# Start-up loading and the first RMS norm rearranged over the engines, and the last feed-forward up-projection of each quarter reordered

A Trainium2 kernel in raw Bass, reviewed for correctness before it was run.

## The reference

~~~python
import jax
import jax.numpy as jnp
from jax import lax
import numpy as np
D_MODEL = 2048
BATCH = 1
SEQ = 256
DEPTH = 2
N_EVEN = (DEPTH + 1) // 2
N_ODD = DEPTH // 2
FOX_HEADS = 8
FOX_HEAD_DIM = 128
FOX_WIDTH = FOX_HEADS * FOX_HEAD_DIM
Q_BLOCK = 128
RWKV_HEAD_DIM = 64
RWKV_WIDTH = D_MODEL - FOX_WIDTH
RWKV_HEADS = RWKV_WIDTH // RWKV_HEAD_DIM
DECAY_RANK = 96
ICLR_RANK = 96
GATE_RANK = 256
GN_EPS = 64e-5
FOX_COLS = 3 * FOX_WIDTH + FOX_HEADS
RWKV_COLS = 3 * RWKV_WIDTH + DECAY_RANK + ICLR_RANK + GATE_RANK
IN_COLS = FOX_COLS + RWKV_COLS
POOL_WINDOWS = (2, 4, 8, 16)
POOL_GROUPS = len(POOL_WINDOWS)
POOL_GROUP_DIM = D_MODEL // POOL_GROUPS
D_FF = 5632
CONV_WIDTH = 3
RMS_EPS = 1e-6
kernel_name = 'fox_rwkv7_pool_hybrid'
def rmsnorm(x, g):
    xf = x.astype(jnp.float32)
    y = xf * lax.rsqrt(jnp.mean(xf * xf, axis=-1, keepdims=True) + RMS_EPS)
    return (y * g.astype(jnp.float32)).astype(x.dtype)
def token_shift(x):
    return jnp.pad(x, ((0, 0), (1, 0), (0, 0)))[:, :-1]
def forgetting_attention(q, k, v, log_f):
    B, S, H, Dh = q.shape
    nb = S // Q_BLOCK
    c = jnp.cumsum(log_f, axis=1)
    c_keys = c.transpose(0, 2, 1)
    q_blocks = q.reshape(B, nb, Q_BLOCK, H, Dh).transpose(1, 0, 3, 2, 4)
    c_blocks = c.reshape(B, nb, Q_BLOCK, H).transpose(1, 0, 3, 2)
    k_pos = jnp.arange(S)
    scale = Dh ** -0.5
    def one_block(args):
        i, q_i, c_i = args
        s = jnp.einsum('bhqd,bkhd->bhqk', q_i, k, preferred_element_type=jnp.float32) * scale
        s = s + (c_i[..., :, None] - c_keys[..., None, :])
        q_pos = i * Q_BLOCK + jnp.arange(Q_BLOCK)
        causal = k_pos[None, :] <= q_pos[:, None]
        s = jnp.where(causal, s, -jnp.inf)
        p = jax.nn.softmax(s, axis=-1)
        return jnp.einsum('bhqk,bkhd->bqhd', p.astype(v.dtype), v)
    out = lax.map(one_block, (jnp.arange(nb), q_blocks, c_blocks))
    return out.transpose(1, 0, 2, 3, 4).reshape(B, S, H * Dh)
def rwkv7_scan(r, log_w, k, v, a, kk):
    B, S, H, N = r.shape
    def step(state, inp):
        r_t, lw_t, k_t, v_t, a_t, kk_t = inp
        s_kk = jnp.einsum('bhvk,bhk->bhv', state, kk_t)
        state = (state * jnp.exp(lw_t)[:, :, None, :]
                 - s_kk[..., None] * (kk_t * a_t)[:, :, None, :]
                 + v_t[..., None] * k_t[:, :, None, :])
        y_t = jnp.einsum('bhvk,bhk->bhv', state, r_t)
        return state, y_t
    xs = tuple(t.transpose(1, 0, 2, 3) for t in (r, log_w, k, v, a, kk))
    state0 = jnp.zeros((B, H, N, N), jnp.float32)
    _, y = lax.scan(step, state0, xs)
    return y.transpose(1, 0, 2, 3)
def fox_rwkv_layer(x, norm_g, w_in, b_f, shift_mu, w0, w_decay_up, a0, w_iclr_up,
                   w_gate_up, k_k, k_a, r_k, gn_w, gn_b, w_out):
    B, S, _ = x.shape
    f32 = jnp.float32
    h = rmsnorm(x, norm_g)
    p = h @ w_in
    fa = p[..., :FOX_COLS]
    rw = p[..., FOX_COLS:].astype(f32)
    q, k, v, f_logit = jnp.split(fa, [FOX_WIDTH, 2 * FOX_WIDTH, 3 * FOX_WIDTH], axis=-1)
    log_f = jax.nn.log_sigmoid(f_logit.astype(f32) + b_f.astype(f32))
    hs = (B, S, FOX_HEADS, FOX_HEAD_DIM)
    o_a = forgetting_attention(q.reshape(hs), k.reshape(hs), v.reshape(hs), log_f)
    rw = rw + (token_shift(rw) - rw) * shift_mu.astype(f32)
    r, kb, vb, wd, ad, gd = jnp.split(
        rw, [RWKV_WIDTH, 2 * RWKV_WIDTH, 3 * RWKV_WIDTH,
             3 * RWKV_WIDTH + DECAY_RANK, 3 * RWKV_WIDTH + DECAY_RANK + ICLR_RANK], axis=-1)
    log_w = -jnp.exp(-jax.nn.softplus(-(w0.astype(f32) + jnp.tanh(wd) @ w_decay_up.astype(f32))) - 0.5)
    a = jax.nn.sigmoid(a0.astype(f32) + ad @ w_iclr_up.astype(f32))
    g = jax.nn.sigmoid(gd) @ w_gate_up.astype(f32)
    hr = (B, S, RWKV_HEADS, RWKV_HEAD_DIM)
    kk = (kb * k_k.astype(f32)).reshape(hr)
    kk = kk / jnp.maximum(jnp.sqrt(jnp.sum(kk * kk, axis=-1, keepdims=True)), 1e-12)
    kb = kb * (1.0 + (a - 1.0) * k_a.astype(f32))
    r_h, k_h, v_h = r.reshape(hr), kb.reshape(hr), vb.reshape(hr)
    y = rwkv7_scan(r_h, log_w.reshape(hr), k_h, v_h, a.reshape(hr), kk)
    mu = jnp.mean(y, axis=-1, keepdims=True)
    var = jnp.mean(jnp.square(y - mu), axis=-1, keepdims=True)
    y = ((y - mu) * lax.rsqrt(var + GN_EPS) * gn_w.astype(f32).reshape(RWKV_HEADS, RWKV_HEAD_DIM)
         + gn_b.astype(f32).reshape(RWKV_HEADS, RWKV_HEAD_DIM))
    y = y + jnp.sum(r_h * k_h * r_k.astype(f32), axis=-1, keepdims=True) * v_h
    o_b = (y.reshape(B, S, RWKV_WIDTH) * g).astype(x.dtype)
    mixed = jnp.concatenate([o_a.astype(x.dtype), o_b], axis=-1)
    return x + mixed @ w_out
def pool_layer(x, norm_g, w_pool, pool_scale):
    B, S, D = x.shape
    h = rmsnorm(x, norm_g).astype(jnp.float32).reshape(B, S, POOL_GROUPS, POOL_GROUP_DIM)
    cs = jnp.pad(jnp.cumsum(h, axis=1), ((0, 0), (1, 0), (0, 0), (0, 0)))
    t = jnp.arange(S)
    win = jnp.array(POOL_WINDOWS, dtype=jnp.int32)
    lo = jnp.maximum(t[:, None] + 1 - win[None, :], 0)
    grp = jnp.arange(POOL_GROUPS)[None, :]
    window_sum = cs[:, 1:] - cs[:, lo, grp]
    count = jnp.minimum(t[:, None] + 1, win[None, :]).astype(jnp.float32)
    pooled = window_sum / count[None, :, :, None] - h
    y = jnp.einsum('bsgc,gcd->bsgd', pooled.astype(x.dtype), w_pool).reshape(B, S, D)
    return x + y * pool_scale
def conv_ffn(x, norm_g, w_up, conv_w, conv_b, w_down):
    h = rmsnorm(x, norm_g)
    u = h @ w_up
    C = u.shape[-1]
    u = lax.conv_general_dilated(
        u, conv_w[:, None, :].astype(u.dtype), window_strides=(1,),
        padding=[(CONV_WIDTH - 1, 0)], dimension_numbers=('NWC', 'WIO', 'NWC'),
        feature_group_count=C) + conv_b
    gate, val = jnp.split(u, 2, axis=-1)
    return x + (jax.nn.silu(gate) * val) @ w_down
def setup_inputs(seed: int = 0) -> dict:
    key = jax.random.key(seed)
    ks = iter(jax.random.split(key, 32))
    f32 = jnp.float32
    def nrm(shape, scale):
        return jax.random.normal(next(ks), shape, f32) * scale
    def uni(shape, lo, hi):
        return jax.random.uniform(next(ks), shape, f32, lo, hi)
    E, O, L, D = N_EVEN, N_ODD, DEPTH, D_MODEL
    return {
        'x': nrm((BATCH, SEQ, D), 1.0),
        'mix_norm': 1.0 + nrm((E, D), 0.02),
        'w_in': nrm((E, D, IN_COLS), D ** -0.5),
        'b_f': uni((E, FOX_HEADS), 1.0, 6.0),
        'shift_mu': uni((E, RWKV_COLS), 0.0, 1.0),
        'w0': uni((E, RWKV_WIDTH), -6.0, -1.0),
        'w_decay_up': nrm((E, DECAY_RANK, RWKV_WIDTH), 0.1 * DECAY_RANK ** -0.5),
        'a0': nrm((E, RWKV_WIDTH), 0.1),
        'w_iclr_up': nrm((E, ICLR_RANK, RWKV_WIDTH), ICLR_RANK ** -0.5),
        'w_gate_up': nrm((E, GATE_RANK, RWKV_WIDTH), GATE_RANK ** -0.5),
        'k_k': 0.85 + nrm((E, RWKV_WIDTH), 0.02),
        'k_a': 1.0 + nrm((E, RWKV_WIDTH), 0.02),
        'r_k': nrm((E, RWKV_HEADS, RWKV_HEAD_DIM), 0.1),
        'gn_w': 1.0 + nrm((E, RWKV_WIDTH), 0.02),
        'gn_b': nrm((E, RWKV_WIDTH), 0.02),
        'w_out': nrm((E, D, D), D ** -0.5),
        'pool_norm': 1.0 + nrm((O, D), 0.02),
        'w_pool': nrm((O, POOL_GROUPS, POOL_GROUP_DIM, POOL_GROUP_DIM), POOL_GROUP_DIM ** -0.5),
        'pool_scale': uni((O, D), 0.5, 1.0),
        'ffn_norm': 1.0 + nrm((L, D), 0.02),
        'w_ffn_up': nrm((L, D, 2 * D_FF), D ** -0.5),
        'conv_w': nrm((L, CONV_WIDTH, 2 * D_FF), CONV_WIDTH ** -0.5),
        'conv_b': nrm((L, 2 * D_FF), 0.02),
        'w_ffn_down': nrm((L, D_FF, D), D_FF ** -0.5),
        'final_norm': 1.0 + nrm((D,), 0.02),
    }
def reference(x, mix_norm, w_in, b_f, shift_mu, w0, w_decay_up, a0, w_iclr_up, w_gate_up,
              k_k, k_a, r_k, gn_w, gn_b, w_out, pool_norm, w_pool, pool_scale,
              ffn_norm, w_ffn_up, conv_w, conv_b, w_ffn_down, final_norm):
    e = 0
    o = 0
    for layer in range(DEPTH):
        if layer % 2 == 0:
            x = fox_rwkv_layer(x, mix_norm[e], w_in[e], b_f[e], shift_mu[e], w0[e],
                               w_decay_up[e], a0[e], w_iclr_up[e], w_gate_up[e],
                               k_k[e], k_a[e], r_k[e], gn_w[e], gn_b[e], w_out[e])
            e += 1
        else:
            x = pool_layer(x, pool_norm[o], w_pool[o], pool_scale[o])
            o += 1
        x = conv_ffn(x, ffn_norm[layer], w_ffn_up[layer], conv_w[layer], conv_b[layer],
                     w_ffn_down[layer])
    return rmsnorm(x, final_norm)
_drawn_inputs = setup_inputs
def setup_inputs(seed=0):
    import zlib
    import numpy as np
    out = dict(_drawn_inputs(seed))
    spreads = {}
    factors = {'mix_norm': 3.088,
     'w_decay_up': 37.473,
     'a0': 3.545,
     'k_k': 64.0,
     'k_a': 6.352,
     'gn_w': 51.752,
     'gn_b': 59.472,
     'pool_norm': 46.256,
     'ffn_norm': 11.438,
     'conv_b': 11.661,
     'final_norm': 8.057}
    for name, (base, spread) in spreads.items():
        noise = np.random.default_rng([zlib.crc32(name.encode()), seed]).standard_normal(out[name].shape)
        drawn = base * np.exp(spread * noise) if base else spread * noise
        out[name] = jnp.asarray(drawn.astype(out[name].dtype))
    for name, factor in factors.items():
        out[name] = (out[name] * factor).astype(out[name].dtype)
    return out
~~~

## The kernel before

This version passed the check below.

Parts that the change does not touch are left out, as marked.

~~~python
from contextlib import ExitStack, contextmanager
import concourse.bass as bass
from concourse import mybir
F32 = mybir.dt.float32
F32R = mybir.dt.float32r
U8 = mybir.dt.uint8
ALU = mybir.AluOpType
ACT = mybir.ActivationFunctionType
AX = mybir.AxisListType
P = 128
T = 256
D = 2048
DC = D // P
HEADS = 8
PAIRS = 8
LORA = 96
D_FF = 5632
QUARTERS = 4
FC = D_FF // P // QUARTERS
RMS_EPS = 1e-6
GN_EPS = 64e-5
EXP_HALF = 0.6065306597126334
ATT_SCALE = P ** -0.5
SLOTS = 4
UA = 8 * P
UB = FC * P
LEVELS = 6
MU_R, MU_K, MU_V, W0, A0, K_K, K_A, R_K, GN_W, GN_B = range(10)
ONE_LOW, ONE_UP, IDENT, HEAD_BLOCKS, CAUSAL, MASKS = 6, 7, 8, 9, 10, 11
TILES = 6
G_LOW, G_IN, G_OUT = 2, PAIRS * TILES // 2, DC // 2
G_UP, G_DOWN, G_POOL = FC, DC // SLOTS, 2
G_QUARTER = G_UP + G_DOWN
FIRST_IN = G_LOW
FIRST_OUT = FIRST_IN + G_IN
FIRST_FFN0 = FIRST_OUT + G_OUT
FIRST_POOL = FIRST_FFN0 + QUARTERS * G_QUARTER
FIRST_FFN1 = FIRST_POOL + G_POOL
FIRST_FFN = (FIRST_FFN0, FIRST_FFN1)
R_QUARTER = 2 * G_UP + 4 * G_DOWN
R_POOL = 2 * FIRST_FFN0 + QUARTERS * R_QUARTER
R_FFN = (2 * FIRST_FFN0, R_POOL + DC)
class Chain:
    def __init__(self, eng, sem):
        self.eng, self.sem, self.base, self.k = eng, sem, 0, 0
    def link(self, ins):
        self.k += 1
        ins.then_inc(self.sem, 1)
        self.eng.wait_ge(self.sem, self.base + self.k)
    def mark(self, ins):
        self.k += 1
        ins.then_inc(self.sem, 1)
        return self.base + self.k
    def done(self, count):
        self.eng.wait_ge(self.sem, count)
    @contextmanager
    def loop(self, count, per, start=0):
# ... lines 58 to 62 left out
        self.base, self.k = base + per * (count - start), 0
def chunk(t, c, lo=0, hi=T):
    return t[:, bass.ds(c, 1), lo:hi].rearrange("p o t -> p (o t)")
def trunk(nc, x_in, gains, wa, wb, mix_p, mu0, b_f, lora, conv_p, pool_p, mats, inv_count, out):
    with ExitStack() as ctx:
        def sb(name, shape, dt=F32):
            return ctx.enter_context(nc.sbuf_tensor(name, shape, dt))
        def sem(name):
            return ctx.enter_context(nc.semaphore(name))
# ... lines 72 to 99 left out
        def shared(name, shape, dt=F32):
            return scope.enter_context(nc.sbuf_tensor(name, shape, dt))
# ... lines 102 to 137 left out
        scope.close()
        u_t = sb("u_t", [P, 4, T])
        invc = sb("invc", [P, 4, T])
        win = sb("win", [P, 2, 16 + T])
        win_b = sb("win_b", [P, 2, 16 + T])
        sq_by = sb("sq_by", [P, 2, T])
        acc = [ctx.enter_context(nc.psum_tensor(f"acc{b}", [P, 512], F32)) for b in range(2)]
        aux = ctx.enter_context(nc.psum_tensor("aux", [P, 6, 512], F32))
        params_landed = sem("params_landed")
        x_landed = sem("x_landed")
        w_landed = [sem(f"w_landed{s}") for s in range(SLOTS)]
        names = {}
        def S(name):
            if name not in names:
                names[name] = sem(name)
            return names[name]
        hi_ready, lo_ready, units_done = S("hi_ready"), S("lo_ready"), S("units_done")
        acc_free = S("acc_free")
        x_done = S("x_chunks_final")
        def mat_b(k, n):
            return mat[:, k:k + 1, :].to_broadcast([P, n, P])
        block = ctx.enter_context(nc.Block())
        @block.sync
        def _(sp):
            sp.dma_start(x[:], x_in).then_inc(x_landed, 16)
            sp.dma_start(gain[:], gains).then_inc(params_landed, 16)
            for s in range(SLOTS):
                sp.dma_start(w_raw[:, s, 0:UA], wa[s]).then_inc(w_landed[s], 16)
            for dst, src in ((mixp, mix_p), (mu_low, mu0), (bf, b_f), (mat, mats), (convp, conv_p),
                             (poolp, pool_p)):
                sp.dma_start(dst[:], src).then_inc(params_landed, 16)
            def load(w, first, g, n, cols):
                with sp.Fori(0, n) as i:
                    for s in range(SLOTS):
                        sp.wait_ge(lo_ready, 4 * i + (4 * g + s - 3))
                        src = w[bass.ds(4 * i + (4 * first + s), 1)].rearrange("o p c -> (o p) c")
                        sp.dma_start(w_raw[:, s, 0:cols], src).then_inc(w_landed[s], 16)
            load(wa, 1, 1, FIRST_FFN0 - 1, UA)
            sp.wait_ge(S("mixed_ready"), PAIRS + HEADS)
            sp.dma_start(invc[:], inv_count).then_inc(S("counts_landed"), 16)
            g, a, b = FIRST_FFN0, FIRST_FFN0, 0
            for layer in range(2):
                for q in range(QUARTERS):
                    load(wa, a, g, G_UP, UA)
                    load(wb, b, g + G_UP, G_DOWN, UB)
                    g, a, b = g + G_QUARTER, a + G_UP, b + G_DOWN
                if layer == 0:
                    load(wa, a, g, G_POOL, UA)
                    g, a = g + G_POOL, a + G_POOL
            for c in range(0, DC, 4):
                sp.wait_ge(S("out_ready"), c + 4)
                sp.dma_start(out[:, c:c + 4], x[:, c:c + 4]).then_inc(S("out_stored"), 16)
            sp.wait_ge(S("out_stored"), 16 * DC // 4)
        @block.gpsimd
        def _(pool):
            consts = S("consts_ready")
            for t, v in ((ones, 1.0), (e_pad, 0.0), (cum, 0.0), (akr, 0.0),
                         (abr, 0.0), (al, 0.0), (forget_sel, 0.0)):
                nc.gpsimd.memset(t[:], v).then_inc(consts, 1)
            pool.wait_ge(consts, N_CONSTS)
            def norm(n, k):
                if k:
                    pool.wait_ge(S("square_sum_ps"), n)
                nc.gpsimd.memset(ssum[:], 0.0).then_inc(S("sum_cleared"), 1)
                pool.wait_ge(S("sum_cleared"), k + 1)
                with pool.Fori(0, DC) as c:
                    pool.wait_ge(x_done, c + (DC * (n - 1) + 1))
                    nc.gpsimd.tensor_tensor(sq[:], chunk(x, c), chunk(x, c), ALU.mult).then_inc(S("squared"), 1)
                    pool.wait_ge(S("squared"), c + (DC * k + 1))
                    nc.gpsimd.tensor_tensor(ssum[:], ssum[:], sq[:], ALU.add).then_inc(S("summed"), 1)
                    pool.wait_ge(S("summed"), c + (DC * k + 1))
            with pool.Fori(0, PAIRS) as j:
                pool.wait_ge(S("al_masked"), 2 * j + 2)
                for lv in range(LEVELS):
                    if lv:
                        pool.wait_ge(S("w1_ps"), LEVELS * j + lv)
                    nc.gpsimd.tensor_tensor(off[:], al[:], mat_b(lv, 4), ALU.mult).then_inc(S("off_ready"), 1)
            norm(1, 0)
            norm(2, 1)
            own = Chain(pool, S("pool_own"))
            own.link(nc.gpsimd.memset(win_b[:, :, 0:16], 0.0))
            pool.wait_ge(S("pads_ready"), 1)
            pool.wait_ge(S("counts_landed"), 16)
            for c in range(DC // 2, DC):
                pool.wait_ge(acc_free, R_POOL + c - DC // 2 + 3)
                windows(nc.gpsimd, own, c, c // 4, win_b, pooled, invc)
                pool.sem_inc(S("pooled_ready"), 1)
            norm(4, 2)
        @block.scalar
        def _(act):
            def hi(g, s, cols):
                act.wait_ge(w_landed[s], 16 * g + 32)
                act.wait_ge(units_done, 4 * g + (s + 1))
                nc.scalar.activation(w_hi[:, s, 0:cols], w_raw[:, s, 0:cols], ACT.Identity).then_inc(hi_ready, 1)
            def tile(g, e, cols):
                hi(g, 2 * e, cols)
                hi(g, 2 * e + 1, cols)
            def root(n):
                act.wait_ge(S("mean_square_ready"), n + 1)
                nc.scalar.activation(ms[:], ms[:], ACT.Sqrt).then_inc(S("rms_ready"), 1)
            def next_h(which, c, n):
                act.wait_ge(x_done, n)
                nc.scalar.activation(chunk(h, c), chunk(x, c), ACT.Identity,
                                     scale=gain[:, which, bass.ds(c, 1)]).then_inc(S("h_hi_ready"), 1)
            def squares(c, k):
                if k > 1:
                    act.wait_ge(S("square_added"), k - 1 if k <= DC else k - 2)
                nc.scalar.activation(sq_by[:, c % 2], x[:, c], ACT.Square).then_inc(S("act_squared"), 1)
            act.dma_start(lora_w[:], lora[0, :, 0:2]).then_inc(S("lora_landed"), 16)
            act.dma_start(gate_w[:], lora[0, :, 2:4]).then_inc(S("gate_landed"), 16)
            act.wait_ge(x_landed, 16)
            act.wait_ge(params_landed, 16 * N_PARAMS)
            for s in range(SLOTS):
                act.wait_ge(w_landed[s], 16)
                nc.scalar.activation(w_hi[:, s, 0:UA], w_raw[:, s, 0:UA], ACT.Identity).then_inc(hi_ready, 1)
            for c in range(DC):
                nc.scalar.activation(h[:, c, 0:T], x[:, c], ACT.Identity,
                                     scale=gain[:, 0, c:c + 1]).then_inc(S("h_hi_ready"), 1)
                squares(c, c)
            root(0)
            for g in range(G_LOW):
                for e in range(2):
                    tile(g, e, UA)
            act.wait_ge(S("low_shifted"), 1)
            nc.scalar.activation(low[0:LORA, 1], low[0:LORA, 1], ACT.Tanh).then_inc(S("low_tanh"), 1)
            nc.scalar.activation(low[:, 2:4], low[:, 2:4], ACT.Tanh, scale=0.5).then_inc(S("low_tanh"), 1)
            act.wait_ge(S("forget_abs"), 1)
            fg = forget[LORA:LORA + HEADS, 1]
            nc.scalar.activation(fg, fg, ACT.Exp, scale=-1.0).then_inc(S("forget_exp"), 1)
            act.wait_ge(S("forget_exp"), 1)
            nc.scalar.activation(fg, fg, ACT.Ln, bias=ones[LORA:LORA + HEADS, 0:1]).then_inc(S("forget_ln"), 1)
            def unit_hi(i, u):
                hi(TILES // 2 * i + (FIRST_IN + u // SLOTS), u % SLOTS, UA)
            def low_rank(i):
                par = lambda k: mixp[:, bass.ds(i, 1), k]
                act.wait_ge(S("lora_ps"), i + 1)
                act.dma_start(lora_w[:], lora[bass.ds(i + 1, 1), :, 0:2].rearrange("o p a b -> (o p) a b")) \
                    .then_inc(S("lora_landed"), 16)
                nc.scalar.activation(iclr[:], aux[:, 4, 0:T], ACT.Tanh, scale=0.5, bias=par(A0))
                nc.scalar.activation(log_w[:], aux[:, 4, T:2 * T], ACT.Tanh, scale=0.5, bias=par(W0)) \
                    .then_inc(S("lora_read"), 1)
            def decays(i):
# ... lines 280 to 290 left out
            def copy_ru(j, k):
                act.wait_ge(S("ru_ps"), 4 * j + (k + 1))
                nc.scalar.activation(ru[:, k % 2], aux[:, 0, 0:P], ACT.Identity).then_inc(S("ru_ready"), 1)
            def body(i, mix, load):
                j = i - 1
# ... lines 296 to 316 left out
                if mix:
                    act.wait_ge(S("fox_turned_ps"), j + 1)
                    nc.scalar.activation(prob_t, aux[:, 4, 0:3 * P], ACT.Identity)
                    nc.scalar.activation(v_tok, aux[:, 5, 0:T], ACT.Identity).then_inc(S("fox_turned"), 1)
                    copy_w1(j, 3)
                if load:
# ... lines 323 to 346 left out
                if mix:
                    act.wait_ge(S("y_ps"), j + 1)
                    nc.scalar.activation(y[:], aux[:, 3, 0:T], ACT.Identity).then_inc(S("y_ready"), 1)
                    act.wait_ge(S("gate_ps"), j + 1)
                    act.dma_start(gate_w[:], lora[bass.ds(j + 1, 1), :, 2:4].rearrange("o p a b -> (o p) a b")) \
                        .then_inc(S("gate_landed"), 16)
                    nc.scalar.activation(gate[:], aux[:, 3, 0:T], ACT.Identity).then_inc(S("gate_read"), 1)
                    act.wait_ge(S("y_centred"), j + 1)
                    nc.scalar.activation(y_sq[:], y[:], ACT.Square).then_inc(S("y_squared"), 1)
                if load:
                    unit_hi(i, 10)
# ... lines 358 to 377 left out
            act.wait_ge(S("gate_landed"), 16 * (PAIRS + 1))
            with act.Fori(0, PAIRS + HEADS) as c:
                nc.scalar.activation(chunk(act_in, c), chunk(mixed, c), ACT.Identity).then_inc(S("mixed_hi_ready"), 1)
            def out_group(i, cols=UA):
                for e in range(2):
                    tile(i + FIRST_OUT, e, cols)
                    next_h(2, 2 * i + e, 2 * i + (e + 1))
            with act.Fori(0, G_OUT) as i:
                out_group(i)
            def feature_hi(pair, c):
                act.wait_ge(S("product_ready"), pair + 1)
                nc.scalar.activation(chunk(act_in, c), u_t[:, 3], ACT.Identity).then_inc(S("feature_hi_ready"), 1)
            def tap(n, conv, e):
                act.wait_ge(acc_free, n + e + 3)
                par = lambda k: convp[:, bass.ds(conv + e, 1), k]
                nc.scalar.activation(u_t[:, e], e_pad[:, e, 2:], ACT.Identity, scale=par(2), bias=par(3)) \
                    .then_inc(S("tap_ready"), 1)
            def up_pair(g, n, pair, c, conv, cols, first=False):
                hi(g, 0, cols)
                if not first:
                    feature_hi(pair - 1, c - 1)
                hi(g, 1, cols)
                tap(n, conv, 0)
                hi(g, 2, cols)
                act.wait_ge(S("gate_ready"), pair + 1)
                nc.scalar.activation(u_t[:, 2], u_t[:, 0], ACT.Tanh, scale=0.5).then_inc(S("tanh_ready"), 1)
                hi(g, 3, cols)
                tap(n, conv, 1)
            for layer in range(2):
                g0, n0, p0 = FIRST_FFN[layer], R_FFN[layer], layer * QUARTERS * G_UP
                for q in range(QUARTERS):
                    if q == 0:
                        root(1 + 2 * layer)
                    up_pair(g0, n0, p0, 0, 2 * p0, UA, first=True)
                    with act.Fori(1, G_UP - 1) as i:
                        up_pair(i + g0, 2 * i + n0, i + p0, i, 2 * i + 2 * p0, UA)
                    last = G_UP - 1
                    up_pair(g0 + last, n0 + 2 * last, p0 + last, last, 2 * (p0 + last), UB)
                    feature_hi(p0 + last, last)
                    to_pool = layer == 0 and q == QUARTERS - 1
                    def down_unit(i, s, cols):
                        if cols:
                            hi(i + (g0 + G_UP), s, cols)
                        if to_pool:
                            next_h(1, 4 * i + s, 4 * i + (DC + s + 1))
                    with act.Fori(0, G_DOWN - 1) as i:
                        for s in range(SLOTS):
                            down_unit(i, s, UB)
                    for s in range(SLOTS):
                        down_unit(G_DOWN - 1, s, None if layer == 1 and q == QUARTERS - 1 else UA)
                    g0, n0, p0 = g0 + G_QUARTER, n0 + R_QUARTER, p0 + G_UP
                if layer == 0:
                    hi(FIRST_POOL, 0, UA)
                    root(2)
                    for u in range(1, 4 * G_POOL):
                        hi(FIRST_POOL + u // 4, u % 4, UA)
                    for c in range(DC):
                        next_h(3, c, 2 * DC + c + 1)
                        squares(c, DC + c)
            root(4)
        @block.vector
        def _(dve):
            own = Chain(dve, S("dve_own"))
            tt, ts, stt = nc.vector.tensor_tensor, nc.vector.tensor_scalar, nc.vector.scalar_tensor_tensor
            dve.sem_inc(acc_free, 2)
            def lo(g, s, cols):
                dve.wait_ge(hi_ready, 4 * g + (s + 5))
                tt(w_lo[:, s, 0:cols], w_raw[:, s, 0:cols], w_hi[:, s, 0:cols].bitcast(F32), ALU.subtract) \
# ... lines 446 to 458 left out
            def split(dst, c, src):
                own.link(nc.vector.tensor_copy(chunk(dst, c), src))
                return tt(chunk(dst, c, T, 2 * T), src, chunk(dst, c).bitcast(F32), ALU.subtract)
            def next_h(which, c, n):
                dve.wait_ge(S("h_hi_ready"), n)
                stt(out=chunk(h, c, T, 2 * T), in0=chunk(x, c), scalar=gain[:, which, bass.ds(c, 1)],
                    in1=chunk(h, c).bitcast(F32), op0=ALU.mult, op1=ALU.subtract).then_inc(S("h_ready"), 1)
            def mean_square(n):
                dve.wait_ge(S("square_sum_ps"), n + 1)
                ts(ms[:], aux[:, 4, 0:T], 1.0 / D, RMS_EPS, ALU.mult, ALU.add).then_inc(S("mean_square_ready"), 1)
                dve.wait_ge(S("rms_ready"), n + 1)
                nc.vector.reciprocal(rstd[:], ms[:]).then_inc(S("rstd_ready"), 1)
                dve.wait_ge(S("rstd_ready"), n + 1)
            dve.wait_ge(params_landed, 16 * N_PARAMS)
            dve.wait_ge(S("consts_ready"), N_CONSTS)
            for s in range(SLOTS):
                lo(-1, s, UA)
            for c in range(2):
                own.link(nc.vector.tensor_copy(mask[:, c].rearrange("p (a b) -> p a b", a=3), mat[:, MASKS:MASKS + 3]))
            ts(mixp[:, :, W0:A0 + 1], mixp[:, :, W0:A0 + 1], 0.5, None, ALU.mult).then_inc(S("halved"), 1)
            with dve.Fori(0, DC) as c:
                next_h(0, c, c + 1)
            mean_square(0)
            for g in range(G_LOW):
                for e in range(2):
                    n = 2 * g + e
                    lo(g, 2 * e, UA)
                    scaled_result(e, n % 2, n)
                    lo(g, 2 * e + 1, UA)
                    if n == 0:
                        rows = slice(LORA, LORA + HEADS)
                        fx, fm = forget[rows, 0], forget[rows, 1]
                        own.link(ts(fx, e_pad[rows, 0, 2:], bf[rows, 0:1], None, ALU.add))
                        stt(out=fm, in0=fx, scalar=-1.0, in1=fx, op0=ALU.mult, op1=ALU.max) \
                            .then_inc(S("forget_abs"), 1)
                    rows = LORA if n < 2 else P
                    ins = shifted(low[0:rows, n], e, mu_low[0:rows, n:n + 1], rows)
                    if n < 3:
                        own.link(ins)
                    else:
                        ins.then_inc(S("low_shifted"), 1)
            dve.wait_ge(S("low_tanh"), 2)
            ts(low[:, 2:4], low[:, 2:4], 0.5, 0.5, ALU.mult, ALU.add).then_inc(S("low_ready"), 1)
            dve.wait_ge(S("forget_ln"), 1)
            rows = slice(LORA, LORA + HEADS)
# ... lines 504 to 695 left out
            def add_to_x(c, bank, n, done, final):
                dve.wait_ge(units_done, done)
                ins = tt(chunk(x, c), chunk(x, c), acc[bank][:, 0:T], ALU.add)
                if final is None:
                    ins.then_inc(acc_free, 1)
                else:
                    ins.then_inc(x_done, 1)
                    dve.wait_ge(x_done, final)
                    dve.sem_inc(acc_free, 1)
            with own.loop(G_OUT, 0) as i:
                for e in range(2):
                    lo(i + FIRST_OUT, 2 * e, UA)
                    add_to_x(2 * i + e, e, 2 * i + (2 * FIRST_OUT + e), 4 * i + (4 * FIRST_OUT + 2 * e + 2),
                             2 * i + (e + 1))
                    lo(i + FIRST_OUT, 2 * e + 1, UA)
                    next_h(2, 2 * i + e, 2 * i + (DC + e + 1))
            mean_square(1)
            def taps(conv, e, k):
                return stt(out=u_t[:, e], in0=e_pad[:, e, k:k + T], scalar=convp[:, bass.ds(conv + e, 1), k],
                           in1=u_t[:, e], op0=ALU.mult, op1=ALU.add)
            def scaled(g, e, n):
                read_result(e, n, 4 * g + (2 * e + 2), times_rstd(e_pad[:, e, 2:]))
            def up_pair(g, n, pair, c, conv, cols, first=False):
                if not first:
                    rest_taps(pair - 1, conv - 2)
                lo(g, 0, cols)
                if not first:
                    rest_product(pair - 1)
                scaled(g, 0, n)
                if not first:
                    rest_lo(pair - 1, c - 1)
                lo(g, 1, cols)
                dve.wait_ge(S("tap_ready"), 2 * pair + 1)
                own.link(taps(conv, 0, 1))
                taps(conv, 0, 0).then_inc(S("gate_ready"), 1)
                lo(g, 2, cols)
                scaled(g, 1, n + 1)
                lo(g, 3, cols)
            def rest_taps(pair, conv):
                dve.wait_ge(S("tap_ready"), 2 * pair + 2)
                t = own.mark(taps(conv, 1, 1))
                dve.wait_ge(S("tanh_ready"), pair + 1)
                own.mark(stt(out=u_t[:, 2], in0=u_t[:, 2], scalar=1.0, in1=u_t[:, 0], op0=ALU.add, op1=ALU.mult))
                own.done(t)
                own.value = own.mark(taps(conv, 1, 0))
            def rest_product(pair):
                own.done(own.value)
                stt(out=u_t[:, 3], in0=u_t[:, 2], scalar=0.5, in1=u_t[:, 1], op0=ALU.mult, op1=ALU.mult) \
                    .then_inc(S("product_ready"), 1)
            def rest_lo(pair, c):
                dve.wait_ge(S("feature_hi_ready"), pair + 1)
                tt(chunk(act_in, c, T, 2 * T), u_t[:, 3], chunk(act_in, c).bitcast(F32), ALU.subtract) \
                    .then_inc(S("features_ready"), 1)
            for layer in range(2):
                dve.wait_ge(S("rstd_ready"), 2 + 2 * layer)
                g0, n0, p0 = FIRST_FFN[layer], R_FFN[layer], layer * QUARTERS * G_UP
                for q in range(QUARTERS):
                    final = q == QUARTERS - 1
                    last = G_UP - 1
                    up_pair(g0, n0, p0, 0, 2 * p0, UA, first=True)
                    with own.loop(last, 4, start=1) as i:
                        up_pair(i + g0, 2 * i + n0, i + p0, i, 2 * i + 2 * p0, UA)
                    up_pair(g0 + last, n0 + 2 * last, p0 + last, last, 2 * (p0 + last), UB)
                    rest_taps(p0 + last, 2 * (p0 + last))
                    rest_product(p0 + last)
                    rest_lo(p0 + last, last)
                    g1, n1 = g0 + G_UP, n0 + 2 * G_UP
                    def down_group(i, cols):
                        for s in range(SLOTS):
                            add_to_x(4 * i + s, s % 2, 4 * i + (n1 + s), 4 * i + (4 * g1 + s + 1),
                                     4 * i + (DC * (1 + 2 * layer) + s + 1) if final else None)
                            if cols:
                                lo(i + g1, s, cols)
                            if final and layer == 0:
                                next_h(1, 4 * i + s, 4 * i + (2 * DC + s + 1))
                    with dve.Fori(0, G_DOWN - 1) as i:
                        down_group(i, UB)
                    down_group(G_DOWN - 1, None if final and layer == 1 else UA)
                    g0, n0, p0 = g0 + G_QUARTER, n0 + R_QUARTER, p0 + G_UP
                mean_square(2 + 2 * layer)
                if layer == 0:
                    def prepared(c):
                        next_h(3, c, 3 * DC + c + 1)
                    zero = own.mark(nc.vector.memset(win[:, :, 0:16], 0.0))
                    nc.vector.memset(pooled[:, :, 0:16], 0.0).then_inc(S("pads_ready"), 1)
# ... lines 781 to 803 left out
        def _(pe):
# ... lines 805 to 812 left out
            def tile(g, e, bank, n, src, ready, count, between=None, each=None):
                pe.wait_ge(acc_free, n + 1)
                for half in range(2):
                    s = 2 * e + half
                    pe.wait_ge(lo_ready, 4 * g + (s + 1))
                    if each is None:
                        pe.wait_ge(ready, count - (8 if half == 0 else 1))
                    for b in range(8):
                        c = 8 * half + b
                        if c == DC - 1 or each is not None:
                            pe.wait_ge(ready, count - (DC - 1 - c))
                        ins = block_product(bank, s, b, src[:, c], c == 0, c == DC - 1)
                        if b == 7:
                            ins.then_inc(units_done, 1)
                        if each is not None:
                            each(c)
                    if half == 0 and between is not None:
                        square_sum(*between)
            def square_sum(n, k):
                pe.wait_ge(S("summed"), DC * (k + 1))
                mm(aux[:, 4, 0:T], ones[:], ssum[:], start=True, stop=True).then_inc(S("square_sum_ps"), 1)
            def add_square(k):
                pe.wait_ge(S("act_squared"), k + 1)
                ins = mm(aux[:, 4, 0:T], ones[:], sq_by[:, k % 2], start=k % DC == 0, stop=k % DC == DC - 1,
                         skip_group_check=True)
                ins.then_inc(S("square_added") if k % DC < DC - 1 else S("square_sum_ps"), 1)
            pe.wait_ge(params_landed, 16 * N_PARAMS)
            for g in range(G_LOW):
                for e in range(2):
                    tile(g, e, e, 2 * g + e, h, S("h_ready"), DC, each=add_square if g == e == 0 else None)
            heads = [slice(64 * hd, 64 * hd + 64) for hd in range(2)]
            def part(i, t, first, last, load=True):
                if not load:
                    return
                g, e = TILES // 2 * i + (FIRST_IN + t // 2), t % 2
                if first == 0:
                    pe.wait_ge(acc_free, TILES * i + (2 * FIRST_IN + t + 1))
                for c in range(first, last):
                    if c % 8 == 0:
                        pe.wait_ge(lo_ready, 4 * g + (2 * e + c // 8 + 1))
                    ins = block_product(e, 2 * e + c // 8, c % 8, h[:, c], c == 0, c == DC - 1)
                    if c % 8 == 7:
                        ins.then_inc(units_done, 1)
            def low_rank(i):
                pe.wait_ge(S("lora_landed"), 16 * i + 16)
                mm(aux[:, 4, 0:T], lora_w[0:LORA, 0], low[0:LORA, 0], start=True, stop=True)
                mm(aux[:, 4, T:2 * T], lora_w[0:LORA, 1], low[0:LORA, 1], start=True, stop=True) \
                    .then_inc(S("lora_ps"), 1)
            def key_norm(i):
                pe.wait_ge(S("key_squared"), i + 1)
                mm(aux[:, 5, 0:T], mat[:, HEAD_BLOCKS], kn[:], start=True, stop=True).then_inc(S("key_norm_ps"), 1)
            def bonus(i):
                pe.wait_ge(S("bonus_product"), i + 1)
                mm(aux[:, 1, 0:T], mat[:, HEAD_BLOCKS], y_sq[:], start=True, stop=True).then_inc(S("bonus_ps"), 1)
# ... lines 867 to 918 left out
            def outputs(j, c):
                pe.wait_ge(S("ru_ready"), 4 * j + (2 * c + 2))
                if c == 0:
                    mm(aux[:, 2, 0:P], tok[:, 2], tok[:, 0], start=True, stop=False)
                    mm(aux[:, 2, 0:P], tok[:, 3], ru[:, 1], start=False, stop=True).then_inc(S("state_ps"), 1)
                else:
                    mm(aux[:, 3, P:T], state[:], kr[:, 1, P:2 * P], start=True, stop=False, skip_group_check=True)
# ... lines 926 to 932 left out
            def mean_and_gate(j):
# ... lines 934 to 936 left out
                mm(aux[:, 3, 0:T], gate_w[:, 0], low[:, 2], start=True, stop=False)
                mm(aux[:, 3, 0:T], gate_w[:, 1], low[:, 3], start=False, stop=True).then_inc(S("gate_ps"), 1)
            def square_mean(j):
                pe.wait_ge(S("y_squared"), j + 1)
                mm(aux[:, 0, 0:T], mat[:, HEAD_BLOCKS], y_sq[:], start=True, stop=True).then_inc(S("var_ps"), 1)
            def scores(n):
# ... lines 943 to 946 left out
                mm(aux[:, 1, P:3 * P], q[:, P:T], k, start=True, stop=False)
                mm(aux[:, 1, P:3 * P], ones[:], forget_sel[:], start=False, stop=True).then_inc(S("scores_ps"), 1)
            def fox_turned(n):
                pe.wait_ge(S("probs_ready"), n + 1)
# ... lines 951 to 1009 left out
                part(i, 5, 4, 8, load)
                if mix:
                    mean_and_gate(j)
                part(i, 5, 8, 11, load)
                if mix:
                    square_mean(j)
                if load:
                    turned(i)
                part(i, 5, 11, 16, load)
            pe.wait_ge(S("low_ready"), 1)
            body(0, False, True)
            with pe.Fori(1, PAIRS) as i:
                body(i, True, True)
            body(PAIRS, True, False)
            with pe.Fori(0, G_OUT) as i:
                for e in range(2):
                    tile(i + FIRST_OUT, e, e, 2 * i + (2 * FIRST_OUT + e), act_in, S("mixed_ready"), DC)
            for layer in range(2):
                g0, n0, f0 = FIRST_FFN[layer], R_FFN[layer], layer * QUARTERS * G_UP
                for q in range(QUARTERS):
                    def up(i, between=None, each=None):
                        for e in range(2):
                            tile(i + g0, e, e, 2 * i + (n0 + e), h, S("h_ready"), DC * (2 * layer + 2),
                                 between if e == 0 else None, each if e == 0 else None)
                    if q == 0:
                        if layer == 0:
                            up(0, between=(1, 0))
                        else:
                            up(0, each=lambda c: add_square(DC + c))
                        with pe.Fori(1, G_UP) as i:
                            up(i)
                    else:
                        with pe.Fori(0, G_UP) as i:
                            up(i)
                    with pe.Fori(0, G_DOWN) as i:
                        for s in range(SLOTS):
                            pe.wait_ge(acc_free, 4 * i + (n0 + 2 * G_UP + s + 1))
                            pe.wait_ge(lo_ready, 4 * i + (4 * (g0 + G_UP) + s + 1))
                            pe.wait_ge(S("features_ready"), f0 + G_UP - 1)
                            for b in range(FC):
# ... lines 1050 to 1052 left out
                            ins.then_inc(units_done, 1)
                    g0, n0, f0 = g0 + G_QUARTER, n0 + R_QUARTER, f0 + G_UP
                if layer == 1:
                    square_sum(4, 2)
                else:
                    for u, out_chunk in enumerate(POOL_CHUNKS):
                        s, first = u % SLOTS, out_chunk // 4 * 4
                        pe.wait_ge(lo_ready, 4 * FIRST_POOL + u + 1)
                        pe.wait_ge(S("h_ready"), 2 * DC + first + 4)
                        for r in range(2):
                            pe.wait_ge(acc_free, R_POOL + 2 * u + r + 1)
                            for b in range(4):
                                ins = block_product(r, s, 4 * r + b, h[:, first + b], b == 0, b == 3)
                        ins.then_inc(units_done, 1)
                        if u == 0:
                            square_sum(2, 1)
N_CONSTS, N_PARAMS = 7, 7
POOL_CHUNKS = (8, 10, 12, 14, 0, 2, 4, 6)
def windows(eng, own, c, g, win, pooled, invc):
    tt = eng.tensor_tensor
    src = pooled[:, c]
    for k in range(g + 1):
        dst = win[:, k % 2]
        own.link(tt(dst[:, 16:], src[:, 16:16 + T], src[:, 16 - 2 ** k:16 - 2 ** k + T], ALU.add))
        src = dst
    own.link(tt(src[:, 16:], src[:, 16:], invc[:, g], ALU.mult))
    own.link(tt(pooled[:, c, 16:], src[:, 16:], pooled[:, c, 16:], ALU.subtract))
def _tables():
    import numpy as np
    row, col = np.arange(P)[:, None], np.arange(P)[None, :]
    low = lambda b: (row // (2 * b) == col // (2 * b)) & (row // b % 2 == 1) & (col // b % 2 == 0)
# ... lines 1084 to 1089 left out
def _layouts(a):
# ... lines 1091 to 1098 left out
    W = HEADS * P
# ... lines 1100 to 1132 left out
def kernel(**inputs):
# ... lines 1134 to 1137 left out
    args = {k: nc.dram_tensor(f"{k}_dram", v.shape, mybir.dt.from_np(v.dtype), kind="ExternalInput").ap()
            for k, v in arrays.items()}
    out = nc.dram_tensor("out_dram", (P, DC, T), F32, kind="ExternalOutput").ap()
# ... lines 1141 to 1144 left out
~~~

## The change

The change shortens the start of the kernel. The input `x` arrives in four quarters interleaved with the first four weight units, the gains get their own semaphore, and GpSimd takes over the squares of the first norm, so that ScalarE and VectorE can split activations and weights as each piece lands. TensorE starts once the constants are ready and waits for the parameters and the low-rank activations only where it needs them. In the feed-forward, the last up pair of each quarter finishes its features before the fourth weight split, so that the down projection can start sooner.

~~~diff
--- before.py
+++ after.py
@@ -143,9 +143,10 @@
         sq_by = sb("sq_by", [P, 2, T])
         acc = [ctx.enter_context(nc.psum_tensor(f"acc{b}", [P, 512], F32)) for b in range(2)]
         aux = ctx.enter_context(nc.psum_tensor("aux", [P, 6, 512], F32))
         params_landed = sem("params_landed")
-        x_landed = sem("x_landed")
+        gain_landed = sem("gain_landed")
+        x_landed = [sem(f"x_landed{q}") for q in range(4)]
         w_landed = [sem(f"w_landed{s}") for s in range(SLOTS)]
         names = {}
         def S(name):
             if name not in names:
@@ -158,11 +159,12 @@
             return mat[:, k:k + 1, :].to_broadcast([P, n, P])
         block = ctx.enter_context(nc.Block())
         @block.sync
         def _(sp):
-            sp.dma_start(x[:], x_in).then_inc(x_landed, 16)
-            sp.dma_start(gain[:], gains).then_inc(params_landed, 16)
+            sp.dma_start(gain[:], gains).then_inc(gain_landed, 16)
             for s in range(SLOTS):
+                quarter = slice(4 * s, 4 * s + 4)
+                sp.dma_start(x[:, quarter], x_in[:, quarter]).then_inc(x_landed[s], 16)
                 sp.dma_start(w_raw[:, s, 0:UA], wa[s]).then_inc(w_landed[s], 16)
             for dst, src in ((mixp, mix_p), (mu_low, mu0), (bf, b_f), (mat, mats), (convp, conv_p),
                              (poolp, pool_p)):
                 sp.dma_start(dst[:], src).then_inc(params_landed, 16)
@@ -205,8 +207,14 @@
                     nc.gpsimd.tensor_tensor(sq[:], chunk(x, c), chunk(x, c), ALU.mult).then_inc(S("squared"), 1)
                     pool.wait_ge(S("squared"), c + (DC * k + 1))
                     nc.gpsimd.tensor_tensor(ssum[:], ssum[:], sq[:], ALU.add).then_inc(S("summed"), 1)
                     pool.wait_ge(S("summed"), c + (DC * k + 1))
+            for c in range(DC):
+                if c % 4 == 0:
+                    pool.wait_ge(x_landed[c // 4], 16)
+                if c > 1:
+                    pool.wait_ge(S("square_added"), c - 1)
+                nc.gpsimd.tensor_tensor(sq_by[:, c % 2], x[:, c], x[:, c], ALU.mult).then_inc(S("squares_ready"), 1)
             with pool.Fori(0, PAIRS) as j:
                 pool.wait_ge(S("al_masked"), 2 * j + 2)
                 for lv in range(LEVELS):
                     if lv:
@@ -238,23 +246,23 @@
             def next_h(which, c, n):
                 act.wait_ge(x_done, n)
                 nc.scalar.activation(chunk(h, c), chunk(x, c), ACT.Identity,
                                      scale=gain[:, which, bass.ds(c, 1)]).then_inc(S("h_hi_ready"), 1)
-            def squares(c, k):
-                if k > 1:
-                    act.wait_ge(S("square_added"), k - 1 if k <= DC else k - 2)
-                nc.scalar.activation(sq_by[:, c % 2], x[:, c], ACT.Square).then_inc(S("act_squared"), 1)
+            def squares(c):
+                if c:
+                    act.wait_ge(S("square_added"), DC - 1 + c - 1)
+                nc.scalar.activation(sq_by[:, c % 2], x[:, c], ACT.Square).then_inc(S("squares_ready"), 1)
             act.dma_start(lora_w[:], lora[0, :, 0:2]).then_inc(S("lora_landed"), 16)
             act.dma_start(gate_w[:], lora[0, :, 2:4]).then_inc(S("gate_landed"), 16)
-            act.wait_ge(x_landed, 16)
-            act.wait_ge(params_landed, 16 * N_PARAMS)
+            act.wait_ge(gain_landed, 16)
             for s in range(SLOTS):
+                act.wait_ge(x_landed[s], 16)
+                for c in range(4 * s, 4 * s + 4):
+                    nc.scalar.activation(h[:, c, 0:T], x[:, c], ACT.Identity,
+                                         scale=gain[:, 0, c:c + 1]).then_inc(S("h_hi_ready"), 1)
                 act.wait_ge(w_landed[s], 16)
                 nc.scalar.activation(w_hi[:, s, 0:UA], w_raw[:, s, 0:UA], ACT.Identity).then_inc(hi_ready, 1)
-            for c in range(DC):
-                nc.scalar.activation(h[:, c, 0:T], x[:, c], ACT.Identity,
-                                     scale=gain[:, 0, c:c + 1]).then_inc(S("h_hi_ready"), 1)
-                squares(c, c)
+            act.wait_ge(params_landed, 16 * N_PARAMS)
             root(0)
             for g in range(G_LOW):
                 for e in range(2):
                     tile(g, e, UA)
@@ -391,19 +399,23 @@
                 act.wait_ge(acc_free, n + e + 3)
                 par = lambda k: convp[:, bass.ds(conv + e, 1), k]
                 nc.scalar.activation(u_t[:, e], e_pad[:, e, 2:], ACT.Identity, scale=par(2), bias=par(3)) \
                     .then_inc(S("tap_ready"), 1)
-            def up_pair(g, n, pair, c, conv, cols, first=False):
+            def up_pair(g, n, pair, c, conv, cols, first=False, last=False):
                 hi(g, 0, cols)
                 if not first:
                     feature_hi(pair - 1, c - 1)
                 hi(g, 1, cols)
                 tap(n, conv, 0)
                 hi(g, 2, cols)
                 act.wait_ge(S("gate_ready"), pair + 1)
                 nc.scalar.activation(u_t[:, 2], u_t[:, 0], ACT.Tanh, scale=0.5).then_inc(S("tanh_ready"), 1)
-                hi(g, 3, cols)
+                if not last:
+                    hi(g, 3, cols)
                 tap(n, conv, 1)
+                if last:
+                    feature_hi(pair, c)
+                    hi(g, 3, cols)
             for layer in range(2):
                 g0, n0, p0 = FIRST_FFN[layer], R_FFN[layer], layer * QUARTERS * G_UP
                 for q in range(QUARTERS):
                     if q == 0:
@@ -411,10 +423,9 @@
                     up_pair(g0, n0, p0, 0, 2 * p0, UA, first=True)
                     with act.Fori(1, G_UP - 1) as i:
                         up_pair(i + g0, 2 * i + n0, i + p0, i, 2 * i + 2 * p0, UA)
                     last = G_UP - 1
-                    up_pair(g0 + last, n0 + 2 * last, p0 + last, last, 2 * (p0 + last), UB)
-                    feature_hi(p0 + last, last)
+                    up_pair(g0 + last, n0 + 2 * last, p0 + last, last, 2 * (p0 + last), UB, last=True)
                     to_pool = layer == 0 and q == QUARTERS - 1
                     def down_unit(i, s, cols):
                         if cols:
                             hi(i + (g0 + G_UP), s, cols)
@@ -432,9 +443,9 @@
                     for u in range(1, 4 * G_POOL):
                         hi(FIRST_POOL + u // 4, u % 4, UA)
                     for c in range(DC):
                         next_h(3, c, 2 * DC + c + 1)
-                        squares(c, DC + c)
+                        squares(c)
             root(4)
         @block.vector
         def _(dve):
             own = Chain(dve, S("dve_own"))
@@ -468,17 +479,19 @@
                 ts(ms[:], aux[:, 4, 0:T], 1.0 / D, RMS_EPS, ALU.mult, ALU.add).then_inc(S("mean_square_ready"), 1)
                 dve.wait_ge(S("rms_ready"), n + 1)
                 nc.vector.reciprocal(rstd[:], ms[:]).then_inc(S("rstd_ready"), 1)
                 dve.wait_ge(S("rstd_ready"), n + 1)
+            dve.wait_ge(gain_landed, 16)
+            for s in range(SLOTS):
+                dve.wait_ge(x_landed[s], 16)
+                for c in range(4 * s, 4 * s + 4):
+                    next_h(0, c, c + 1)
+                lo(-1, s, UA)
             dve.wait_ge(params_landed, 16 * N_PARAMS)
             dve.wait_ge(S("consts_ready"), N_CONSTS)
-            for s in range(SLOTS):
-                lo(-1, s, UA)
             for c in range(2):
                 own.link(nc.vector.tensor_copy(mask[:, c].rearrange("p (a b) -> p a b", a=3), mat[:, MASKS:MASKS + 3]))
             ts(mixp[:, :, W0:A0 + 1], mixp[:, :, W0:A0 + 1], 0.5, None, ALU.mult).then_inc(S("halved"), 1)
-            with dve.Fori(0, DC) as c:
-                next_h(0, c, c + 1)
             mean_square(0)
             for g in range(G_LOW):
                 for e in range(2):
                     n = 2 * g + e
@@ -714,9 +727,9 @@
                 return stt(out=u_t[:, e], in0=e_pad[:, e, k:k + T], scalar=convp[:, bass.ds(conv + e, 1), k],
                            in1=u_t[:, e], op0=ALU.mult, op1=ALU.add)
             def scaled(g, e, n):
                 read_result(e, n, 4 * g + (2 * e + 2), times_rstd(e_pad[:, e, 2:]))
-            def up_pair(g, n, pair, c, conv, cols, first=False):
+            def up_pair(g, n, pair, c, conv, cols, first=False, last=False):
                 if not first:
                     rest_taps(pair - 1, conv - 2)
                 lo(g, 0, cols)
                 if not first:
@@ -729,8 +742,12 @@
                 own.link(taps(conv, 0, 1))
                 taps(conv, 0, 0).then_inc(S("gate_ready"), 1)
                 lo(g, 2, cols)
                 scaled(g, 1, n + 1)
+                if last:
+                    rest_taps(pair, conv)
+                    rest_product(pair)
+                    rest_lo(pair, c)
                 lo(g, 3, cols)
             def rest_taps(pair, conv):
                 dve.wait_ge(S("tap_ready"), 2 * pair + 2)
                 t = own.mark(taps(conv, 1, 1))
@@ -754,12 +771,9 @@
                     last = G_UP - 1
                     up_pair(g0, n0, p0, 0, 2 * p0, UA, first=True)
                     with own.loop(last, 4, start=1) as i:
                         up_pair(i + g0, 2 * i + n0, i + p0, i, 2 * i + 2 * p0, UA)
-                    up_pair(g0 + last, n0 + 2 * last, p0 + last, last, 2 * (p0 + last), UB)
-                    rest_taps(p0 + last, 2 * (p0 + last))
-                    rest_product(p0 + last)
-                    rest_lo(p0 + last, last)
+                    up_pair(g0 + last, n0 + 2 * last, p0 + last, last, 2 * (p0 + last), UB, last=True)
                     g1, n1 = g0 + G_UP, n0 + 2 * G_UP
                     def down_group(i, cols):
                         for s in range(SLOTS):
                             add_to_x(4 * i + s, s % 2, 4 * i + (n1 + s), 4 * i + (4 * g1 + s + 1),
@@ -831,13 +845,13 @@
             def square_sum(n, k):
                 pe.wait_ge(S("summed"), DC * (k + 1))
                 mm(aux[:, 4, 0:T], ones[:], ssum[:], start=True, stop=True).then_inc(S("square_sum_ps"), 1)
             def add_square(k):
-                pe.wait_ge(S("act_squared"), k + 1)
+                pe.wait_ge(S("squares_ready"), k + 1)
                 ins = mm(aux[:, 4, 0:T], ones[:], sq_by[:, k % 2], start=k % DC == 0, stop=k % DC == DC - 1,
                          skip_group_check=True)
                 ins.then_inc(S("square_added") if k % DC < DC - 1 else S("square_sum_ps"), 1)
-            pe.wait_ge(params_landed, 16 * N_PARAMS)
+            pe.wait_ge(S("consts_ready"), N_CONSTS)
             for g in range(G_LOW):
                 for e in range(2):
                     tile(g, e, e, 2 * g + e, h, S("h_ready"), DC, each=add_square if g == e == 0 else None)
             heads = [slice(64 * hd, 64 * hd + 64) for hd in range(2)]
@@ -853,8 +867,9 @@
                     ins = block_product(e, 2 * e + c // 8, c % 8, h[:, c], c == 0, c == DC - 1)
                     if c % 8 == 7:
                         ins.then_inc(units_done, 1)
             def low_rank(i):
+                pe.wait_ge(S("low_ready"), 1)
                 pe.wait_ge(S("lora_landed"), 16 * i + 16)
                 mm(aux[:, 4, 0:T], lora_w[0:LORA, 0], low[0:LORA, 0], start=True, stop=True)
                 mm(aux[:, 4, T:2 * T], lora_w[0:LORA, 1], low[0:LORA, 1], start=True, stop=True) \
                     .then_inc(S("lora_ps"), 1)
@@ -1015,9 +1030,9 @@
                     square_mean(j)
                 if load:
                     turned(i)
                 part(i, 5, 11, 16, load)
-            pe.wait_ge(S("low_ready"), 1)
+            pe.wait_ge(params_landed, 16 * N_PARAMS)
             body(0, False, True)
             with pe.Fori(1, PAIRS) as i:
                 body(i, True, True)
             body(PAIRS, True, False)
@@ -1065,9 +1080,9 @@
                                 ins = block_product(r, s, 4 * r + b, h[:, first + b], b == 0, b == 3)
                         ins.then_inc(units_done, 1)
                         if u == 0:
                             square_sum(2, 1)
-N_CONSTS, N_PARAMS = 7, 7
+N_CONSTS, N_PARAMS = 7, 6
 POOL_CHUNKS = (8, 10, 12, 14, 0, 2, 4, 6)
 def windows(eng, own, c, g, win, pooled, invc):
     tt = eng.tensor_tensor
     src = pooled[:, c]
~~~

## The check

The check is the build for the chip, then a run in the instruction-level simulator with its race detector on. The run must end, and the outputs must be finite and agree with the reference within bounds. The ways it can end:

A. it passes
B. a data race: two accesses to the same memory (SBUF, PSUM or DRAM) that nothing orders, a PSUM bank conflict among them
C. a semaphore race: a wait that different increments can meet, or an increment or clear that is not ordered with a wait and can change what the wait sees
D. deadlock or hang: instructions wait on each other for ever, whether the build finds the cycle, the simulator stops, or the run times out
E. NaN or inf turns up in an output or on the way
F. wrong values: finite, but they differ from the reference by more than the check allows
G. a read of memory that was never written or still holds another tile's data, or an access out of bounds
H. the build refuses the kernel: no space, an operand or instruction that the hardware rules do not allow, or a check of the builder such as low-precision accumulation
I. the chip stops the program with an error

## The review, before the run

**`squares_ready`, `square_added` and `sq_by` (most changed, least trusted).** In the first norm GpSimd writes `sq_by[:, c % 2]` and increments `squares_ready`. TensorE waits `k + 1` and reads the slot.
- Slot reuse: chunk c needs the read of c-2, which brings `square_added` to c-1. The code waits `c - 1`, and the largest wait is 14 of the 15 increments in that round.
- Second round: ScalarE is now the producer and waits `DC - 1 + c - 1`. For c=2 that is 16, the read of k=16. For c=15 it is 29, the read of k=29. Both match slot parity.
- c=0 has no wait and c=1 waits a value already reached. Their slots were last read at k=14 and k=15. Those reads precede the `square_sum_ps` increment of k=15, then `mean_square(0)`, then ScalarE's `root(0)`, so they are ordered.
- Two engines increment `squares_ready`. GpSimd's 16 are all consumed by `add_square(15)` before that same chain lets ScalarE reach its first `squares(c)`. A wait for 17 or more can be met only by ScalarE.

**Aliasing of `sq_by`.** It is allocated after `scope.close()`, so it may overlay scoped tensors. The earlier kernel also wrote it at start-up, unordered with the constant memsets, the LoRA loads and the `mask` copies, and that kernel passed. Later scoped writers still follow `square_sum_ps`.

**Loads and parameters.** Six DMAs now increment `params_landed`, and `N_PARAMS` is 6. Each `x_landed[s]` and `gain_landed` has one DMA and a wait of 16. ScalarE and VectorE wait on the gain. GpSimd, ScalarE and VectorE each wait on the quarter they read. ScalarE and VectorE wait for all parameters before using `mixp`, `mat` or `bf`. GpSimd's use of `mat` still follows VectorE through `al_masked`.

**Start-up cycle.** ScalarE does four `h` chunks and then `w_hi[s]`. VectorE does the matching four `next_h` and then `lo(-1, s)`, which waits `hi_ready` s+1. TensorE needs `lo_ready` 1 at chunk 0 and 2 at chunk 8, plus `h_ready` c+1. GpSimd depends only on `x_landed` and `square_added`. ScalarE no longer depends on TensorE here, so no cycle exists.

**TensorE waits.** `ones` is now covered directly by `consts_ready`. The low tiles do not use `mat`, and `params_landed` is awaited before `body(0, False, True)`. The `low_ready` wait moves into `low_rank`, the first reader of `low`; `mean_and_gate` comes in a later trip. Running `part(0, 0)` earlier is safe: it waits `acc_free` 5 (result 2 read) and `lo_ready` 9 (`lo(1, 0)`). `aux[:, 4]` was read by `mean_square(0)` before any result was released.

**Last up pair.** ScalarE order is hi2, tanh, tap1, `feature_hi`, hi3. VectorE order is lo2, `scaled(g, 1)`, `rest_taps`, `rest_product`, `rest_lo`, lo3.
- `scaled(g, 1)` needs units_done 4g+4, which depends on `lo(g-1, 3)` and not on the deferred `lo(g, 3)`.
- `tap(n, conv, 1)` needs `acc_free` n+4, which `scaled` supplies.
- `feature_hi` needs the product, which needs tap1 and tanh. `rest_lo` needs `feature_hi`. lo3 needs hi3. The order is acyclic.
- The down projection's slot 3 needs lo3, but VectorE reaches `add_to_x` only afterwards.
- `hi_ready` and `lo_ready` keep their slot order, so SP's load waits are unaffected.
- `own` makes the same marks in the same order. The loop body is still 3 + 1 = 4 per trip, and `own.value` is set just before each `rest_product`.
- The e_pad read in `rest_taps` follows its write through `acc_free` and `tap_ready`. `u_t[:, 3]` is rewritten only after `rest_lo(pair - 1)`.
- The arguments `pair`, `conv`, `c` equal the former explicit ones.

**Numerics, shapes and space.** The product x·x replaces `Square` in fp32. The same GpSimd form already exists in `norm`. `x_in[:, quarter]` matches its destination. Four semaphores are added and no SBUF or PSUM.

A 91%, B 3%, C 2%, D 2%, E 0.3%, F 0.7%, G 0.5%, H 0.4%, I 0.1%.

Forecast: A

## The result

The version passed the check.

## Which parts matter

Each of these was run through the same check:

- the change without its part at lines 758 to 839 (from `up_pair(g0 + last, n0 + 2 * last, p0 + last, last, 2 * (p0 + last), UB`) of the kernel before: deadlocked ("DeadlockException: Deadlock detected! / simulate(): machine quiescent with 45 timeline(s) still parked — deadlock: /   core 0 I-10959: parked on SemWait { wait: SyncWait { sync_type: semaphore, id: 111, ant_name: Some("lo_ready"), wait_mode: sem_ge_reg, wait_value: None, wait_reg: Some("SP_tmp_74") }, receive_overhead_ns: 0 }")

## Why

The version holds because each moved step keeps a wait ahead of its first use, and the engines that hand work to each other changed order together.

**Squares of the first norm.** GpSimd now writes `sq_by[:, c % 2]` and increments `squares_ready`; TensorE waits `pe.wait_ge(S("squares_ready"), k + 1)`.
- Slot reuse is ordered by `pool.wait_ge(S("square_added"), c - 1)`. At c=2 it waits for 1, which is the read of chunk 0.
- A wait smaller by one would let GpSimd overwrite a slot that TensorE may still be reading (not run).

**The same buffer in the pool layer.** ScalarE is the producer there.
- The sixteenth product of the first round increments `square_sum_ps`, so that round leaves `square_added` at 15.
- `act.wait_ge(S("square_added"), DC - 1 + c - 1)` gives 16 at c=2, the read of k=16. A count lower by one would be met already at c=2 and would not protect that slot (not run).
- Two engines raise `squares_ready`, but `add_square(15)`, `mean_square(0)` and `root(0)` separate their rounds.

**Start-up.** Each x quarter has its own semaphore and one DMA, waited for at 16. `N_PARAMS` fell to 6 because `gain` left `params_landed`. Left at 7, the three waits for 112 could never be met by six DMAs giving 96 (not run).

**Last up pair.**
- ScalarE runs tap 1, `feature_hi(pair, c)`, then `hi(g, 3, cols)`. VectorE runs `rest_taps`, `rest_product`, `rest_lo`, then `lo(g, 3, cols)`.
- `scaled(g, 1, n + 1)` needs `units_done` 4g+4, so `lo_ready` 4g+4. That is `lo(g - 1, 3)`, because the four start-up splits shift the count by one group. The postponed split is therefore not needed.

**The run with a part left out.** The part spans three edits: VectorE's last-pair call, the semaphore name in `add_square`, and TensorE's wait before the low tiles. Without it the simulator stopped in a deadlock.

Two causes follow from the code.
- The first in code order is at start-up. TensorE's first tile calls `add_square(0)`, which would again wait for `act_squared`, and no line shown still increments it. Later in that call stands the increment of `square_added`.
  - GpSimd does chunks 0 and 1 and then waits for `square_added` 1.
  - VectorE finishes its splits and waits in `mean_square(0)` for `square_sum_ps`. ScalarE waits in `root(0)` for VectorE.
  - `lo_ready` stays at 4, and SP waits for 5 in its second trip of the first `load`. This fits the parked `lo_ready` wait with an SP register, which is a follower and not the root.
- The second is never reached in that run. With only VectorE's call in its old form, ScalarE's `feature_hi` stands before its `hi(g, 3)` and waits for `product_ready`. VectorE's `lo(g, 3)` stands before `rest_product` and waits for `hi_ready`. Each would wait for the other (not run alone).

**Not settled.** The message names one parked timeline of 45, so the choice of root rests on reading. The three edits were not left out singly, and neither were the other parts of the change. No time was shown, so the gain is open. The overlay of `sq_by` on scoped tensors lies in lines left out; the pass with the race detector is the evidence there.

## On a chip

The pass says nothing of speed on a chip. GpSimd's squares can now run beside VectorE's two-input `stt` in `next_h`, and the SBUF page of the Trainium skill says a VectorE instruction with two SBUF inputs contends with a GpSimd instruction that reads SBUF, the later one being fully blocked. No chip run was shown.

## The review in hindsight

The forecast was right. Two steps decided it. One was writing both engines' orders for the last up pair side by side and finding that "`scaled(g, 1)` needs units_done 4g+4, which depends on `lo(g-1, 3)` and not on the deferred `lo(g, 3)`". The other was following `squares_ready` and `square_added` over both rounds with numbers. These are the places the left-out run touched: a semaphore name that must match on both sides, and an order that two engines must share.

One step was thin. On the overlay of `sq_by` the review argued that the earlier kernel wrote it at start-up too "and that kernel passed". The writer had changed from ScalarE to GpSimd, so the earlier orderings do not carry over by themselves. The lines that would close it are left out above, and the passing run with the race detector is the evidence for it.

## What to carry to other kernels

When work moves to another engine, check that every waiter and every incrementer of the renamed semaphore changed; a wait that nothing increments stops every engine behind it. When two engines hand data back and forth, write both new orders side by side and look for a wait on each side that stands before the increment the other needs. The parked wait in a deadlock message may be a follower, so trace it back to a missing increment or to a cycle of waits.
